# A change to a kernel

A Trainium2 kernel in Tile. Each change is traced through the code before it is run; then its result is given, and at the end why.

## The inputs

From the reference program:

~~~python
D_MODEL = 1024
BATCH = 1
SEQ = 256
DEPTH = 2
GRID_W = 64
CTX_LEN = 256
EPS = 1e-6
N_MOD = 6
A_HEADS = 4
A_HEAD_DIM = 128
A_CHUNK = 128
A_WIDTH = A_HEADS * A_HEAD_DIM
B_HEADS = 4
B_DK = 64
B_DV = 128
B_QK = B_HEADS * B_DK
B_V = B_HEADS * B_DV
B_GATE_RANK = 16
B_GATE_TEMP = 16.0
B_CHUNK = 64
B_COLS = 2 * B_QK + 2 * B_V + 2 * B_GATE_RANK
EVEN_IN = 2 * A_WIDTH + B_COLS
EVEN_OUT = A_WIDTH + B_V
C_HEADS = 16
C_NOPE = 64
C_ROPE = 32
C_VDIM = 64
C_Q_RANK = 256
C_KV_RANK = 256
ODD_SPLITS = (C_Q_RANK, C_KV_RANK, C_ROPE)
ODD_IN = C_Q_RANK + C_KV_RANK + C_ROPE
C_OUT = C_HEADS * C_VDIM
C_SCALE = (C_NOPE + C_ROPE) ** -0.5
Q_BLOCK = 128
ROPE_BASE = 10000.0
FF_HIDDEN = 2816
N_EXPERTS = 8
TOP_K = 2
MOE_HIDDEN = 3584
N_EVEN = (DEPTH + 1) // 2
N_ODD = DEPTH // 2
kernel_name = 'hybrid_dit_gmlp_gla_mla_moe'
~~~

The reference program's inputs, by name, type and shape:

~~~text
x: float32 [1, 256, 1024]
c: float32 [1, 1024]
ctx: float32 [1, 256, 1024]
c_ctx: float32 [1024]
mod_w: float32 [2, 1024, 6144]
mod_b: float32 [2, 6144]
norm_mix_g: float32 [2, 1024]
norm_ffn_g: float32 [2, 1024]
final_g: float32 [1024]
ev_w_in: float32 [1, 1024, 2592]
a_ln_g: float32 [1, 512]
a_ln_b: float32 [1, 512]
a_ws: float32 [1, 4, 128, 128]
a_bs: float32 [1, 4, 128]
b_gate_w: float32 [1, 2, 16, 256]
b_gate_b: float32 [1, 2, 256]
b_norm_g: float32 [1, 128]
ev_w_out: float32 [1, 1024, 1024]
od_w_in: float32 [1, 1024, 544]
c_q_norm_g: float32 [1, 256]
c_w_uq: float32 [1, 256, 1536]
c_kv_norm_g: float32 [1, 256]
c_w_ukv: float32 [1, 256, 2048]
od_w_out: float32 [1, 1024, 1024]
ff_w_gate: float32 [1, 1024, 2816]
ff_w_up: float32 [1, 1024, 2816]
ff_w_down: float32 [1, 2816, 1024]
moe_router: float32 [1, 1024, 8]
moe_w_gate: float32 [1, 8, 1024, 3584]
moe_w_up: float32 [1, 8, 1024, 3584]
moe_w_down: float32 [1, 8, 3584, 1024]
~~~

## The kernel

This version passes the check below. Parts that the changes do not touch are left out, as marked.

~~~python
import numpy as np
from contextlib import ExitStack
import concourse.bass as bass
import concourse.tile as tile
from concourse import mybir
from concourse.masks import make_identity
from concourse._compat import with_exitstack
F = mybir.dt.float32
R = mybir.dt.float32r
I32 = mybir.dt.int32
AF = mybir.ActivationFunctionType
OP = mybir.AluOpType
AX = mybir.AxisListType
P = 128
D = 1024
T = 512
NCTX = 256
KD = D // P
EPS = 1e-6
FF = 2816
E = 8
HID = 3584
HEADS = 16
SCALE = 96.0 ** -0.5
BIG = 1.0e4
C_MODB = 0
C_NMIX = 96
C_NFFN = 112
C_C = 128
C_CCTX = 136
C_FIN = 144
C_GATEB = 152
C_BNORM = 156
C_QN = 157
C_KVN = 159
NCOL = 161
STREAMS = ((0, slice(0, NCTX)), (1, slice(NCTX, T)))
LAT = ((1, slice(0, T - NCTX)),)
@with_exitstack
def hybrid_kernel(ctx: ExitStack, tc: tile.TileContext, A, out, dbg=None, stop=None):
    nc = tc.nc
    v, s, g, pe, sy = nc.vector, nc.scalar, nc.gpsimd, nc.tensor, nc.sync
    cp = ctx.enter_context(tc.tile_pool(name="cp", bufs=1))
    sp = ctx.enter_context(tc.tile_pool(name="sp", bufs=4))
    pools = {"c": cp, "h": ctx.enter_context(tc.tile_pool(name="h", bufs=8))}
    def phase(psum, **tags):
        if "stack" in pools:
            pools["stack"].close()
        st = pools["stack"] = ExitStack()
        for tag, n in psum.items():
            pools[tag] = st.enter_context(tc.tile_pool(name="p_" + tag, bufs=n, space=bass.MemoryType.PSUM))
        for tag, n in tags.items():
            pools[tag] = st.enter_context(tc.tile_pool(name="p_" + tag, bufs=n))
    ctx.callback(lambda: pools["stack"].close())
    def C(shape, name, dt=F):
        return pools["c"].tile(shape, dt, tag=name, name=name)
    def U(name, dt=F, tag="u", n=512):
        return pools[tag].tile([P, n], dt, tag=tag, name=name)
    def HL(name):
        return U(name + "_h", R, "hi", 2048), U(name + "_l", R, "lo", 2048)
    def PS(name, tag="ps"):
        return pools[tag].tile([P, 512], F, tag=tag, name=name)
    def f(t):
        return t.bitcast(F)
    def raw(src, name):
        t = U(name, F, "w", 2048)
        n = 1
        for d in src.shape[1:]:
            n *= d
        tv = t[:, :n]
        if len(src.shape) == 3:
            tv = tv.rearrange("p (k n) -> p k n", k=src.shape[1])
        sy.dma_start(tv, src)
        return t, n
    def piece(src, name):
        t, n = raw(src, name)
        hi, lo = HL(name)
        s.activation(hi[:, :n], t[:, :n], AF.Copy)
        v.tensor_sub(lo[:, :n], t[:, :n], f(hi[:, :n]))
        k = src.shape[1]
        return (hi[:, :n].rearrange("p (k n) -> p k n", k=k),
                lo[:, :n].rearrange("p (k n) -> p k n", k=k))
    def rows(src, k):
        return src.rearrange("(k p) n -> p k n", p=P)
    def split(hi, lo, src):
        s.activation(hi, src, AF.Copy)
        v.tensor_sub(lo, src, f(hi))
    def mm3(o, pairs, start=True, stop=True):
        n = len(pairs)
        for i, (lh, ll, rh, rl) in enumerate(pairs):
            pe.matmul(o, lh, rh, start=start and i == 0, stop=False)
            pe.matmul(o, lh, rl, start=False, stop=False)
            pe.matmul(o, ll, rh, start=False, stop=stop and i == n - 1)
    phase(dict(ps=3, pg=3, px=2), w=3, hi=2, lo=2, u=6, n=16, g=14, ya=4, kz=2, qz=4, sm=2, S=4, e=4)
    cols = C([P, NCOL], "cols")
    sy.dma_start(cols, A["cols"])
    ident = C([P, P], "ident")
# ... lines 98 to 108 left out
    def load_h():
        hs = []
        for k in range(KD):
            t = U(f"h{k}", tag="h")
            sy.dma_start(t, A["hT"][k * P:(k + 1) * P, :])
            hs.append(t)
        return hs
    mc = [C([P, 48, 2], f"mc{l}") for l in range(2)]
# ... lines 117 to 119 left out
        ps = PS(f"mod{l}{G}", "px")
# ... lines 121 to 129 left out
        pt = PS(f"mt{l}{G}", "px")
        for i in range(4):
            pe.transpose(pt[:, i * P:(i + 1) * P], ev[:, i * P:(i + 1) * P], ident)
        src = pt.rearrange("p (i j x) -> p j i x", i=4, j=4)
        b0 = C_MODB + 48 * l + 16 * G
        for st in range(2):
# ... lines 136 to 148 left out
    def step(n=1):
        for _ in range(n):
            while background:
                if next(background[0], "end") != "end":
                    break
                background.pop(0)
    def drain():
        while background:
            step()
    class Rstd:
        def __init__(self, W, n, name, tiles=KD, tag="u", ptag="px", each=False):
            self.W, self.n, self.name, self.tiles, self.tag, self.k, self.each = W, n, name, tiles, tag, 0, each
            self.ps = PS(name + "ss", ptag)
        def add(self, *ts):
            last = self.tiles - 1
            for t in ts:
                q = U(f"{self.name}sq{self.k}", tag=self.tag)
                s.activation(q[:, :self.W], t, AF.Square)
                if self.k == max(0, self.tiles - 3):
                    s.activation(sp.tile([P, 1], F, tag="junk", name=self.name + "junk"), q[:, 0:1], AF.Sqrt)
                if 0 < self.k < last and not self.each:
                    v.tensor_add(q[:, :self.W], q[:, :self.W], self.acc[:, :self.W])
                self.acc = q
                if self.each or self.k >= last - 1:
                    for x in range(self.W // P):
                        c = x + self.k * self.W // P * self.each
                        pe.matmul(self.ps[:, c:c + 1], q[:, x * P:(x + 1) * P], ones[:, 0:1],
                                  start=x == 0 and self.k == (0 if self.each else max(0, last - 1)),
                                  stop=self.k == last and x == self.W // P - 1)
                self.k += 1
        def done(self):
            r = sp.tile([P, 16], F, tag="rstd", name=self.name + "r")
            m = self.W // P * (self.tiles if self.each else 1)
            s.activation(r[:, :m], self.ps[:, :m], AF.Sqrt, bias=epsc, scale=1.0 / self.n)
            v.reciprocal(r[:, :m], r[:, :m])
            return r
    def rstd_cols(tiles, W, n, name, tag="u", each=False):
        acc = Rstd(W, n, name, len(tiles), tag, each=each)
        acc.add(*tiles)
        return acc.done()
    def spread(r, c0, W, name):
        ps = PS(name + "b", "px")
        for x in range(W // P):
            dg = sp.tile([P, P], F, tag="diag", name=f"{name}d{x}")
            v.tensor_scalar(dg, ident, r[:, c0 + x:c0 + x + 1], None, op0=OP.mult)
            pe.matmul(ps[:, x * P:(x + 1) * P], ones, dg, start=True, stop=True)
        return ps
    def rstd_of(tiles, W, n, name, tag="u"):
        return spread(rstd_cols(tiles, W, n, name, tag), 0, W, name)
    def norm_mod(hs, W, streams, a, mcl, sh, name, r):
        r = spread(r, 0, W, name)
        his, los, ts = [], [], []
        def low(k):
            for st, sl in streams:
                v.scalar_tensor_tensor(los[k][:, sl], ts[k][:, sl], mcl[:, sh + k, st:st + 1], f(his[k][:, sl]),
                                       op0=OP.add, op1=OP.subtract)
# ... lines 205 to 217 left out
        return his, los
    def residual(k, ps, mcl, gi, streams, hs):
        for st, sl in streams:
            v.scalar_tensor_tensor(hs[k][:, sl], ps[:, sl], mcl[:, gi + k, st:st + 1], hs[k][:, sl],
                                   op0=OP.mult, op1=OP.add)
    w_in = A["ev_w_in"][0]
    def w_in_piece(c0, n, name):
        return piece(rows(w_in[:, c0:c0 + n], KD), name)
    first = mod_steps(0, 0)
    for _ in range(4):
# ... lines 228 to 230 left out
    for _ in first:
# ... lines 232 to 236 left out
    def proj_T(c0, n, name, pre=None):
        for j in range(0, n, 256):
            m = min(256, n - j)
            wh, wl = pre or w_in_piece(c0 + j, m, f"{name}{j}")
            step(2)
            for cc in range(0, m, P):
                ps = PS(f"{name}ps{j + cc}")
                mm3(ps, [(wh[:, k, cc:cc + P], wl[:, k, cc:cc + P], nh[k], nl[k]) for k in range(KD)])
                yield (j + cc) // P, ps
    def proj_tok(c0, name):
        for j in range(2):
            wh, wl = w_in_piece(c0 + 256 * j, 256, f"{name}{j}")
            step(2)
            for tp in range(2):
                ps = PS(f"{name}ps{j}{tp}")
                for t in range(2):
                    tt = slice((2 * tp + t) * P, (2 * tp + t + 1) * P)
                    o = ps[:, 256 * t:256 * (t + 1)]
                    mm3(o, [(nh[k][:, tt], nl[k][:, tt], wh[:, k], wl[:, k]) for k in range(KD)])
                    yield 2 * tp + t, slice(256 * j, 256 * (j + 1)), o
# ... lines 257 to 285 left out
    for _, ps in proj_T(2464, 128, "gf", wgf):
        s.activation(gft, ps, AF.Copy)
    DP = [(d, p) for d in range(2) for p in range(2)]
    z4, a4 = U("z4", F, "kz", 2048), U("a4", F, "kz", 2048)
    for i, (d, p) in enumerate(DP):
        ps = PS(f"lg{d}{p}", "pg")
# ... lines 292 to 306 left out
    for p, ps in proj_T(1280, 256, "kx", wk):
        kt[p] = U(f"k{p}", tag="g")
        s.activation(kt[p], ps, AF.Copy)
    for p, ps in proj_T(1024, 256, "qx"):
# ... lines 311 to 313 left out
    for t, cc, ps in proj_tok(1536, "vx"):
# ... lines 315 to 318 left out
    for p in range(2):
        ki, S = {}, {}
        for d in range(2):
# ... lines 322 to 330 left out
            decay = sp.tile([P, 8], F, tag="decay", name=f"dec{d}{p}")
# ... lines 332 to 391 left out
    for hd, ps in proj_T(2048, 512, "rx"):
# ... lines 393 to 401 left out
    for t, nm in ((lng, "a_ln_g"), (lnb, "a_ln_b"), (bsb, "a_bs")):
        a = A[nm]
        sy.dma_start(t, bass.AP(tensor=a.tensor, offset=a.offset, ap=[[0, P], [1, 512]]))
# ... lines 405 to 409 left out
    for t, cc, ps in proj_tok(512, "zv"):
# ... lines 411 to 421 left out
    for hd, ps in proj_T(0, 512, "ux"):
# ... lines 423 to 434 left out
    yh, yl = [], []
# ... lines 436 to 439 left out
    if dbg:
        dbg("yh", [f(t) for t in yh])
    def out_proj(w, xh, xl, W, mcl, gi, streams, hs, name, after=None):
        for j in range(4):
            wh, wl = piece(rows(w[:, 256 * j:256 * (j + 1)], KD), f"{name}{j}")
            for cc in range(2):
                ps = PS(f"{name}p{j}{cc}")
                mm3(ps[:, :W], [(wh[:, k, P * cc:P * (cc + 1)], wl[:, k, P * cc:P * (cc + 1)],
                                 xh[k][:, :W], xl[k][:, :W]) for k in range(KD)])
                residual(2 * j + cc, ps, mcl, gi, streams, hs)
                if after:
                    after(2 * j + cc)
# ... lines 452 to 458 left out
    phase(dict(ps=6, px=2), n=16, u=20, pad=14, w=4, hi=3, lo=3)
    def ff_piece(i, which):
        return piece(rows(A["ff_w_" + which][0, :, 256 * i:256 * (i + 1)], KD), f"f{which}{i}")
    pre = [ff_piece(0, "gate"), ff_piece(0, "up")]
    nh, nl = norm_mod(h, T, STREAMS, affn[0], mc[0], 24, "m0", r)
    NF = FF // 256
    def ff_down(i, act):
        wh, wl = piece(A["ff_w_down"][0, 256 * i:256 * (i + 1), :].rearrange("(f p) d -> p f d", p=P), f"fd{i}")
        for k in range(KD):
            ps = PS(f"fdp{i}{k}")
            cc = slice(k * P, (k + 1) * P)
            mm3(ps, [(wh[:, j, cc], wl[:, j, cc], act[j][0], act[j][1]) for j in range(2)])
            residual(k, ps, mc[0], 40, STREAMS, h)
    prev = None
# ... lines 473 to 492 left out
        prev = (i, act)
# ... lines 494 to 501 left out
    phase(dict(ps=3, sc=2, pt=2, px=1), hi=2, lo=2, o=8, u=5, w=3, n=16, vv=9, kh=5, ph=7, pr=4, lr=9)
    hl = [t[:, NCTX:] for t in h]
    NQ = T - NCTX
    w_in1 = A["od_w_in"][0]
    def swap(dst, src):
        for a in range(2):
            g.tensor_copy(dst[..., :, a, :], src[..., :, 1 - a, :])
# ... lines 509 to 536 left out
        res = []
# ... lines 538 to 550 left out
    ps = PS("krp")
# ... lines 552 to 558 left out
    def two(ap):
        return ap[:, None, NCTX:].to_broadcast([ap.shape[0], 2, NQ])
# ... lines 561 to 573 left out
        res = []
# ... lines 575 to 590 left out
    def up_weights(half):
        t, n = raw(rows(A["c_w_ukv"][0, :, 1024 * half:1024 * (half + 1)], 2), f"wkv{half}")
        tv = t.rearrange("p (k h s c) -> p k s h c", k=2, h=8, s=2)
        eh, el = [x.rearrange("p (k s h c) -> p k s h c", k=2, s=2, h=8) for x in HL(f"wkv{half}")]
        for k in range(2):
            s.activation(eh[:, k], tv[:, k], AF.Copy)
            v.tensor_sub(el[:, k], tv[:, k], f(eh[:, k]))
        return eh, el
    def values(half, eh, el):
        vs = []
        for tt in range(4):
            ps = PS(f"vp{half}{tt}")
            sl = slice(tt * P, (tt + 1) * P)
            mm3(ps, [(ckv[k][0][:, sl], ckv[k][1][:, sl], eh[:, k, 1], el[:, k, 1]) for k in range(2)])
            vh, vl = U(f"vh{half}{tt}", R, "vv"), U(f"vl{half}{tt}", R, "vv")
            split(vh, vl, ps)
            vs.append((vh, vl))
        return vs
    def scores(half, pr, Q, eh, el):
        ps = PS(f"kp{half}{pr}")
        mm3(ps, [(eh[:, k, 0, 2 * pr:2 * pr + 2], el[:, k, 0, 2 * pr:2 * pr + 2], ckv[k][0], ckv[k][1])
                 for k in range(2)])
        res = []
        for j in range(2):
            kh, kl = U(f"kh{half}{pr}{j}", R, "kh"), U(f"kl{half}{pr}{j}", R, "kh")
            split(kh[0:64], kl[0:64], ps[64 * j:64 * j + 64])
            g.tensor_copy(kh[64:96], f(krH[64:96]))
            g.tensor_copy(kl[64:96], f(krL[64:96]))
            for qq in range(2):
                q0 = NQ * j + P * qq
                nm = f"{half}{pr}{j}{qq}"
                sc = PS("sc" + nm, "sc")
                mm3(sc, [(Q[0][0:96, q0:q0 + P], Q[1][0:96, q0:q0 + P], kh[0:96], kl[0:96])])
                mx = sp.tile([P, 1], F, tag="mx", name="mx" + nm)
                v.reduce_max(mx, sc, axis=AX.X)
                v.tensor_scalar(mx, mx, -SCALE, None, op0=OP.mult)
                e = U("pr" + nm, tag="pr")
                sm_ = sp.tile([P, 1], F, tag="sum", name="sum" + nm)
                s.activation(e, sc, AF.Exp, bias=mx, scale=SCALE, accum_out=sm_)
                dg = sp.tile([P, P], F, tag="diag", name="dg" + nm)
                v.reciprocal(sm_, sm_)
                v.tensor_scalar(dg, ident, sm_, None, op0=OP.mult)
                res.append((e, dg))
        return res
    def attend(half, pr, probs, vs, oh, ol):
        pts = []
        for j in range(2):
            for xp in range(2):
                nm = f"{half}{pr}{j}{xp}"
                ps = PS("pt" + nm, "pt")
                for x in range(2):
                    for qq in range(2):
                        e, dg = probs[2 * j + qq]
                        c = (2 * xp + x) * P
                        pe.matmul(ps[:, NQ * x + P * qq:NQ * x + P * (qq + 1)], e[:, c:c + P], dg,
                                  start=True, stop=True)
                ph, pl = U("ph" + nm, R, "ph"), U("pl" + nm, R, "ph")
                split(ph, pl, ps)
                for x in range(2):
                    xs = slice(NQ * x, NQ * (x + 1))
                    pts.append((ph[:, xs], pl[:, xs]))
        o = PS(f"o{half}{pr}")
        c = slice(P * pr, P * (pr + 1))
        for j in range(2):
            mm3(o[:, NQ * j:NQ * (j + 1)],
                [(vs[x][0][:, c], vs[x][1][:, c], pts[4 * j + x][0], pts[4 * j + x][1]) for x in range(4)])
        for j in range(2):
            hs = slice(64 * j, 64 * j + 64)
            split(oh[hs], ol[hs], o[hs, NQ * j:NQ * (j + 1)])
    oh, ol = [], []
    for i in range(4):
        a, b = U(f"oTh{i}", R, "o"), U(f"oTl{i}", R, "o")
        for c in range(2):
            oh.append(a[:, NQ * c:NQ * (c + 1)])
            ol.append(b[:, NQ * c:NQ * (c + 1)])
    prev = None
    qs = [queries(half) for half in range(2)]
    for half in range(2):
        eh, el = up_weights(half)
        vs = None
        for pr in range(4):
            probs = scores(half, pr, qs[half][pr], eh, el)
            if prev is not None:
                attend(*prev)
            if vs is None:
                vs = values(half, eh, el)
            prev = (half, pr, probs, vs, oh[4 * half + pr], ol[4 * half + pr])
    attend(*prev)
    rw, rwa = C([P, KD, E], "rw"), C([P, KD, E], "rwa")
    sy.dma_start(rw, A["moe_router"][0].rearrange("(k p) e -> p k e", p=P))
    rws = C([P, E, KD], "rws")
    v.tensor_tensor(rwa, rw, affn[1][:, :, 1:2].to_broadcast([P, KD, E]), op=OP.mult)
    v.tensor_tensor(rws.rearrange("p e k -> p k e"), rw, mc[1][:, 24:32, 1:2].to_broadcast([P, KD, E]), op=OP.mult)
    rwsum = C([P, E], "rwsum")
    v.reduce_sum(rwsum, rws, axis=AX.X)
    psl = PS("rlog", "sc")
    pe.matmul(psl[:, 2 * E:3 * E], ones, rwsum, start=True, stop=True)
    lg0 = C([P, E], "lg0")
    v.tensor_copy(lg0, psl[:, 2 * E:3 * E])
    m1 = Rstd(NQ, D, "m1", ptag="pt")
    def after(k):
        m1.add(hl[k])
    out_proj(A["od_w_out"][0], oh, ol, NQ, mc[1], 16, LAT, hl, "wo1", after)
    for k in range(KD):
        for tt in range(2):
            pe.matmul(psl[:, E * tt:E * (tt + 1)], hl[k][:, tt * P:(tt + 1) * P], rwa[:, k],
                      start=k == tt == 0, stop=k == KD - 1 and tt == 1)
    if dbg:
        dbg("h_mix1", h)
    if stop == "mix1":
        return
    r = m1.done()
    lg = C([P, 2, E], "lg")
    for tt in range(2):
        v.scalar_tensor_tensor(lg[:, tt], psl[:, E * tt:E * (tt + 1)], r[:, tt:tt + 1], lg0, op0=OP.mult, op1=OP.add)
    phase(dict(ps=4, py=2, px=2), x=9, a=7, mt=8, s=7, y=6, pad=1, c=1, hi=3, lo=3, w=6)
    wg, wu, wd = A["moe_w_gate"], A["moe_w_up"], A["moe_w_down"]
    NB = HID // 512
    XC = 32
    def up_piece(w, e, b, half, name):
        src = w[0, e, 512 * half:512 * (half + 1), 512 * b:512 * (b + 1)]
        if len(src.shape) == 3:
            return src.rearrange("a (k p) n -> p (a k) n", p=P)
        return src.rearrange("(k p) n -> p k n", p=P)
    def down_piece(e, r0):
        src = wd[0, e, r0:r0 + 256, :]
        if len(src.shape) == 3:
            return src.rearrange("a (k p) n -> p (a k) n", p=P)
        return src.rearrange("(k p) n -> p k n", p=P)
    def split_piece(t, n, k, name):
        hi, lo = HL(name)
        s.activation(hi[:, :n], t[:, :n], AF.Copy)
        v.tensor_sub(lo[:, :n], t[:, :n], f(hi[:, :n]))
        return [x[:, :n].rearrange("p (k n) -> p k n", k=k) for x in (t, hi, lo)]
    r = spread(r, 0, NQ, "m1")
    mf = []
    for k in range(KD):
        t = U(f"mf{k}", tag="x")
        v.scalar_tensor_tensor(t[:, :NQ], hl[k], affn[1][:, k, 1:2], r[:, :NQ], op0=OP.mult, op1=OP.mult)
        s.activation(t[:, :NQ], t[:, :NQ], AF.Identity, bias=mc[1][:, 24 + k, 1:2])
        mf.append(t)
    def iota_of(shape, name, pattern, base=0, mult=0):
        t = C(shape, name)
        g.iota(t, pattern=pattern, base=base, channel_multiplier=mult, allow_small_or_imprecise_dtypes=True)
        return t
    iota = iota_of([P, 2 * P], "iota", [[1, 2 * P]])
    iotax = iota_of([P, 4, XC], "iotax", [[0, 4], [1, XC]], base=P)
    ie = iota_of([P, E], "ie", [[1, E]])
    pref = iota_of([P, 2, E], "pref", [[0, 2], [-1, E]], base=8)
    tri = C([P, P], "tri")
    g.memset(tri, 1.0)
    g.affine_select(tri, tri, pattern=[[1, P]], compare_op=OP.is_gt, fill=0.0, base=0, channel_multiplier=-1)
    quarter = C([P, 4], "quarter")
    g.memset(quarter, 0.0)
    for q in range(4):
        g.memset(quarter[32 * q:32 * q + 32, q:q + 1], 1.0)
    mth, mtl = [[None] * 2 for _ in range(2)], [[None] * 2 for _ in range(2)]
    for tt in range(2):
        for half in range(2):
            pt = PS(f"mtp{tt}{half}", "px")
            for x in range(4):
                pe.transpose(pt[:, x * P:(x + 1) * P], mf[4 * half + x][:, tt * P:(tt + 1) * P], ident)
            a, b = U(f"mth{tt}{half}", R, "mt"), U(f"mtl{tt}{half}", R, "mt")
            split(a, b, pt)
            mth[half][tt], mtl[half][tt] = a, b
    def bc(x, shape):
        return x.to_broadcast(shape)
    oneh, top = [], []
    for r_ in range(2):
        mx = C([P, 2, 1], f"top{r_}")
        v.reduce_max(mx[:, :, 0], lg, axis=AX.X)
        eq = C([P, 2, E], f"oh{r_}")
        v.tensor_tensor(eq, lg, bc(mx, [P, 2, E]), op=OP.is_equal)
        v.tensor_mul(eq, eq, pref)
        one = C([P, 2, 1], f"first{r_}")
        v.reduce_max(one[:, :, 0], eq, axis=AX.X)
        v.tensor_tensor(eq, pref, bc(one, [P, 2, E]), op=OP.is_equal)
        if r_ == 0:
            v.scalar_tensor_tensor(lg, eq, -3.0e38, lg, op0=OP.mult, op1=OP.add)
        oneh.append(eq)
        top.append(mx)
    sel = C([P, 2, E], "sel")
    v.tensor_add(sel, oneh[0], oneh[1])
    pcnt = ps = PS("rank")
    pe.matmul(ps[:, 0:E], tri, sel[:, 0], start=True, stop=True)
    pe.matmul(ps[:, E:2 * E], tri, sel[:, 1], start=True, stop=False)
    pe.matmul(ps[:, E:2 * E], ones, sel[:, 0], start=False, stop=True)
    pe.matmul(ps[:, 2 * E:3 * E], ones, sel[:, 0], start=True, stop=False)
    pe.matmul(ps[:, 2 * E:3 * E], ones, sel[:, 1], start=False, stop=True)
    rg = C([P, 2, 2, E], "rg")
    rank, gates = rg[:, 0], rg[:, 1]
    v.tensor_scalar(rank, sel, -BIG, BIG, op0=OP.mult, op1=OP.add)
    v.tensor_add(rank, rank, ps[:, :2 * E].rearrange("p (t e) -> p t e", t=2))
    e2 = C([P, 2, 1], "e2")
    v.tensor_sub(e2, top[1], top[0])
    s.activation(e2, e2, AF.Exp)
    w1 = C([P, 2, 1], "w1")
    v.tensor_scalar(w1, e2, 1.0, None, op0=OP.add)
    v.reciprocal(w1, w1)
    v.tensor_mul(e2, e2, w1)
    v.tensor_tensor(gates, oneh[0], bc(w1, [P, 2, E]), op=OP.mult)
    gt2 = C([P, 2, E], "gt2")
    v.tensor_tensor(gt2, oneh[1], bc(e2, [P, 2, E]), op=OP.mult)
    v.tensor_add(gates, gates, gt2)
    def select(rk, gt, s0, name, more=False):
        def one(places, nm):
            st = U(nm + "s", R, "s")
            sl = [st[:, tt * P:(tt + 1) * P] for tt in range(2)]
            pt = PS(nm + "st", "px")
            for tt in range(2):
                v.tensor_scalar(sl[tt], places, rk[tt], None, op0=OP.is_equal)
                pe.transpose(pt[:, tt * P:(tt + 1) * P], f(sl[tt]), ident)
            for tt in range(2):
                pe.matmul(pt[:, NQ:NQ + 1], f(sl[tt]), gt[tt], start=(tt == 0), stop=(tt == 1))
            gs = sp.tile([P, 1], F, tag="gs", name=nm + "gs")
            v.tensor_copy(gs, pt[:, NQ:NQ + 1])
            return sl, pt, gs
        sl, pt, gs = one(iota[:, s0:s0 + P], name)
        slT = U(name + "sT", R, "s")
        v.tensor_copy(slT[:, :NQ], pt[:, :NQ])
        res = dict(sl=sl, slT=slT, gs=gs, name=name, more=more)
        if more:
            sx, pt, gsx = one(iotax.rearrange("p a b -> p (a b)"), name + "x")
            sxT = []
            for q in range(4):
                if q % 2 == 0:
                    t = U(f"{name}sxT{q}", R, "s")
                sxT.append(t[:, NQ * (q % 2):NQ * (q % 2 + 1)])
                v.tensor_scalar(sxT[q], pt[:, :NQ], quarter[:, q:q + 1], None, op0=OP.mult)
            res.update(sx=sx, sxT=sxT, gsx=gsx)
        return res
    def gather(ga):
        name, sl = ga["name"], ga["sl"]
        xh, xl = ga["x"] = [], []
        for half in range(2):
            for src, dst, nm in ((mth, xh, "xh"), (mtl, xl, "xl")):
                ps = PS(f"{name}{nm}p{half}", "px")
                for x in range(4):
                    for tt in range(2):
                        pe.matmul(ps[:, x * P:(x + 1) * P], src[half][tt][:, x * P:(x + 1) * P], sl[tt],
                                  start=(tt == 0), stop=(tt == 1))
                t = U(f"{name}{nm}{half}", R, "x")
                if nm == "xh":
                    s.activation(t, ps, AF.Copy)
                else:
                    v.tensor_copy(t, ps)
                dst.extend(t[:, x * P:(x + 1) * P] for x in range(4))
        if ga["more"]:
            ps = PS(name + "xx", "px")
            for k in range(KD):
                for i in range(4):
                    src = (mth, mtl)[i // 2][k // 4][i % 2]
                    pe.matmul(ps[:, XC * k:XC * (k + 1)], src[:, (k % 4) * P:(k % 4 + 1) * P],
                              ga["sx"][i % 2][:, :XC], start=(i == 0), stop=(i == 3))
            ga["xx"] = U(name + "xxs", tag="x")
            v.tensor_copy(ga["xx"][:, :XC * KD], ps[:, :XC * KD])
        return ga
    def quarters(o, lhs, w, first, last):
        for q in range(4):
            pe.matmul(o[32 * q:32 * q + 32], lhs, w[q], start=first, stop=last)
    def expert(e, ga, between={}):
        (xh, xl), name, more = ga["x"], ga["name"], ga["more"]
        py = [PS(f"{name}y{x}", "py") for x in range(2)]
        if more:
            xx, pyx = ga["xx"], PS(name + "yx")
        def down(b, ah, al, ax):
            for half in range(2):
                raw_, n = raw(down_piece(e, 512 * b + 256 * half), f"{name}d{b}{half}")
                wf, wh, wl = split_piece(raw_, n, 2, f"{name}d{b}{half}")
                for j in range(2):
                    c = 2 * half + j
                    cs = slice(c * P, (c + 1) * P)
                    first, last = b == 0 and c == 0, b == NB - 1 and c == 3
                    for x in range(2):
                        xs = slice(512 * x, 512 * (x + 1))
                        mm3(py[x], [(ah[:, cs], al[:, cs], wh[:, j, xs], wl[:, j, xs])], start=first, stop=last)
                    if more:
                        quarters(pyx[:, :NQ], ax[:, XC * c:XC * (c + 1)],
                                 [wf[:, j, 256 * q:256 * (q + 1)] for q in range(4)], first, last)
        prev = None
        for b in range(NB):
            if b in between:
                between[b]()
            pss = []
            if more:
                px = PS(f"{name}px{b}")
            for i, (w, nm) in enumerate(((wg, "g"), (wu, "u"))):
                ps = PS(f"{name}{nm}p{b}")
                for half in range(2):
                    raw_, n = raw(up_piece(w, e, b, half, nm), f"{name}{nm}{b}{half}")
                    wf, wh, wl = split_piece(raw_, n, 4, f"{name}{nm}{b}{half}")
                    mm3(ps, [(xh[4 * half + k], xl[4 * half + k], wh[:, k], wl[:, k]) for k in range(4)],
                        start=(half == 0), stop=(half == 1))
                    if more:
                        for k in range(4):
                            kk = 4 * half + k
                            quarters(px[:, P * i:P * (i + 1)], xx[:, XC * kk:XC * (kk + 1)],
                                     [wf[:, k, P * q:P * (q + 1)] for q in range(4)], kk == 0, kk == KD - 1)
                pss.append(ps)
            a = U(f"{name}a{b}", tag="a")
            s.activation(a, pss[0], AF.Silu)
            v.tensor_mul(a, a, pss[1])
            ax = None
            if more:
                a2 = U(f"{name}a2{b}", tag="a")
                s.activation(a2[:, :P], px[:, :P], AF.Silu)
                v.tensor_mul(a2[:, :P], a2[:, :P], px[:, P:2 * P])
            if prev is not None:
                down(*prev)
            pt = PS(f"{name}at{b}", "px")
            for x in range(4):
                pe.transpose(pt[:, x * P:(x + 1) * P], a[:, x * P:(x + 1) * P], ident)
            ah, al = U(f"{name}ah{b}", R, "a"), U(f"{name}al{b}", R, "a")
            split(ah, al, pt)
            if more:
                pt = PS(f"{name}xt{b}", "px")
                pe.transpose(pt[:, :P], a2[:, :P], ident)
                ax = U(f"{name}ax{b}", tag="a")
                v.tensor_copy(ax[:, :P], pt[:, :P])
            prev = (b, ah, al, ax)
        down(*prev)
        yh_, yl_ = [], []
        for x in range(2):
            y = U(f"{name}yf{x}", tag="a")
            v.tensor_scalar(y, py[x], ga["gs"], None, op0=OP.mult)
            a, b = U(f"{name}yh{x}", R, "y"), U(f"{name}yl{x}", R, "y")
            split(a, b, y)
            yh_.append(a)
            yl_.append(b)
        if more:
            y = U(f"{name}yfx", tag="a")
            v.tensor_scalar(y[:, :NQ], pyx[:, :NQ], ga["gsx"], None, op0=OP.mult)
            yxh, yxl = U(f"{name}yxh", R, "y"), U(f"{name}yxl", R, "y")
            split(yxh[:, :NQ], yxl[:, :NQ], y[:, :NQ])
        ga["y"] = yh_, yl_
        if more:
            ga["yx"] = yxh, yxl
    def scatter(ga):
        (yh_, yl_), slT, name, more = ga["y"], ga["slT"], ga["name"], ga["more"]
        if more:
            (yxh, yxl), sxT = ga["yx"], ga["sxT"]
        for k in range(KD):
            ps = PS(f"{name}sc{k}", "px")
            cs = slice((k % 4) * P, (k % 4 + 1) * P)
            ops = [(yh_[k // 4][:, cs], slT[:, :NQ]), (yl_[k // 4][:, cs], slT[:, :NQ])]
            if more:
                cx = slice((k % 2) * P, (k % 2 + 1) * P)
                ops += [(yxh[:, cx], sxT[k // 2]), (yxl[:, cx], sxT[k // 2])]
            for i, (l_, r_) in enumerate(ops):
                pe.matmul(ps[:, :NQ], l_, r_, start=(i == 0), stop=(i == len(ops) - 1))
            residual(k, ps, mc[1], 40, LAT, hl)
    def columns(i):
        src, c = (rg, 0) if i == 0 else (rgo, i - 1)
        return [[src[:, x, tt, c:c + 1] for tt in range(2)] for x in range(2)]
    gat = {0: gather(select(*columns(0), 0, "e0"))}
    NO = E - 1
    cnt, key = C([P, E], "cnt"), C([P, E], "key")
    v.tensor_copy(cnt, pcnt[:, 2 * E:3 * E])
    v.scalar_tensor_tensor(key, cnt, 8.0, ie, op0=OP.mult, op1=OP.subtract)
    v.memset(key[:, 0:1], -100.0)
    gtr, pos = C([P, E, E], "gtr"), C([P, E], "pos")
    v.tensor_tensor(gtr, bc(key[:, None, :], [P, E, E]), bc(key[:, :, None], [P, E, E]), op=OP.is_gt)
    v.reduce_sum(pos, gtr, axis=AX.X)
    oho = C([P, NO, E], "oho")
    v.tensor_tensor(oho, bc(pos[:, None, :], [P, NO, E]), bc(ie[:, :NO, None], [P, NO, E]), op=OP.is_equal)
    pick = C([P, NO, E], "pick")
    idx, cnts = C([P, NO], "idx"), C([P, NO], "cnts")
    for src, dst in ((ie, idx), (cnt, cnts)):
        v.tensor_tensor(pick, oho, bc(src[:, None, :], [P, NO, E]), op=OP.mult)
        v.reduce_sum(dst, pick, axis=AX.X)
    idxi = C([P, NO], "idxi", I32)
    v.tensor_copy(idxi, idx)
    rgo = C([P, 2, 2, NO], "rgo")
    for x in range(2):
        for tt in range(2):
            v.tensor_tensor(pick, oho, bc(rg[:, x, tt][:, None, :], [P, NO, E]), op=OP.mult)
            v.reduce_sum(rgo[:, x, tt], pick, axis=AX.X)
    lens, over = C([P, 4], "lens"), C([P, 5], "over")
    v.tensor_copy(lens[:, 0:1], cnt[:, 0:1])
    v.tensor_copy(lens[:, 2:4], cnts[:, 1:3])
    v.tensor_scalar(lens[:, 1:2], cnts[:, 0:1], -float(XC), None, op0=OP.add)
    v.tensor_scalar(over[:, 0:4], lens, float(P), None, op0=OP.is_gt)
    v.reduce_max(over[:, 4:5], over[:, 0:4], axis=AX.X)
    overi = C([P, 5], "overi", I32)
    v.tensor_copy(overi, over)
    for i in range(E):
        if i == 0:
            er = 0
        else:
            er = bass.ds(nc.values_load(idxi[0:1, i - 1:i], engines=(mybir.EngineType.SP,), min_val=1, max_val=E - 1,
                                        skip_runtime_bounds_check_because="it is a sum of one of 1 .. 7"), 1)
        between = {}
        if i:
            between[1] = lambda: scatter(gat[i - 1])
        if i < E - 1:
            def ahead():
                gat[i + 1] = select(*columns(i + 1), 0, f"e{i + 1}", more=(i == 0))
            between[2] = ahead
            between[5] = lambda: gather(gat[i + 1])
        expert(er, gat[i], between)
    scatter(gat[E - 1])
    some = nc.values_load(overi[0:1, 4:5], min_val=0, max_val=1)
    with tc.If(some == 1):
        cre = C([P, 2, 2, 4], "cre")
        cidx = C([P, 4], "cidx", I32)
        v.tensor_copy(cre[:, :, :, 1:4], rgo[:, :, :, 0:3])
        v.tensor_copy(cre[:, :, :, 0:1], rg[:, :, :, 0:1])
        v.tensor_scalar(cre[:, 0, :, 1:2], cre[:, 0, :, 1:2], -float(XC), None, op0=OP.add)
        v.memset(cidx, 0)
        v.tensor_copy(cidx[:, 1:4], idxi[:, 0:3])
        with tc.For_i(0, 4, 1) as i:
            cur = C([P, 2, 2, 1], "cur")
            for x in range(2):
                v.tensor_copy(cur[:, x], cre[:, x, :, bass.ds(i, 1)])
            er = nc.values_load(cidx[0:1, bass.ds(i, 1)], engines=(mybir.EngineType.SP,), min_val=0, max_val=E - 1,
                                skip_runtime_bounds_check_because="it is 0 or a sum of one of 1 .. 7")
            ga = gather(select([cur[:, 0, tt] for tt in range(2)], [cur[:, 1, tt] for tt in range(2)], P, "x"))
            expert(bass.ds(er, 1), ga)
            scatter(ga)
    r = rstd_of(hl, NQ, D, "fin", "x")
    for k in range(KD):
        t = U(f"out{k}", tag="a")
        v.scalar_tensor_tensor(t[:, :NQ], hl[k], cols[:, C_FIN + k:C_FIN + k + 1], r[:, :NQ],
                               op0=OP.mult, op1=OP.mult)
        sy.dma_start(out[k * P:(k + 1) * P, :], t[:, :NQ])
def _rope_table():
    pos = np.arange(T - NCTX)
    inv = (10000.0 ** (-np.arange(0, 16, 2, dtype=np.float32) / np.float32(16))).astype(np.float32)
    tab = np.zeros((64, T), np.float32)
    tab[:32] = 1.0
    for grp, p in enumerate((pos // 64, pos % 64)):
        ang = (p.astype(np.float32)[None, :] * inv[:, None]).astype(np.float32)
        r0 = 16 * grp
# ... lines 1024 to 1028 left out
_DIRECT = ["mod_w", "a_ln_g", "a_ln_b", "a_bs", "b_gate_w", "ev_w_in", "ev_w_out", "od_w_in", "c_w_uq",
           "c_w_ukv", "od_w_out", "ff_w_gate", "ff_w_up", "ff_w_down", "moe_router", "moe_w_gate",
           "moe_w_up", "moe_w_down"]
def _layout(inputs):
    a = {n: np.ascontiguousarray(inputs[n]) for n in _DIRECT}
    a["hT"] = np.ascontiguousarray(np.concatenate([np.asarray(inputs["ctx"])[0].T, np.asarray(inputs["x"])[0].T], axis=1))
    a["wsT"] = np.ascontiguousarray(np.swapaxes(np.asarray(inputs["a_ws"])[0], 1, 2))
    vecs = ["mod_b", "norm_mix_g", "norm_ffn_g", "c", "c_ctx", "final_g", "b_gate_b", "b_norm_g", "c_q_norm_g", "c_kv_norm_g"]
    a["cols"] = np.ascontiguousarray(np.concatenate([np.asarray(inputs[n]).reshape(-1, P) for n in vecs], axis=0).T)
    a["rope"] = _rope_table()
    return a
def kernel(**inputs):
    import concourse.bacc as _bacc
    import concourse.tile as _tile
    from concourse.bass_utils import run_bass_kernel_spmd as _run
    nc = _bacc.Bacc("TRN2", target_bir_lowering=False, num_devices=1)
    arrays, aps = {}, {}
    for name, a in _layout(inputs).items():
        arrays[f"in_{name}_dram"] = a
        aps[name] = nc.dram_tensor(f"in_{name}_dram", a.shape, mybir.dt.from_np(a.dtype), kind="ExternalInput").ap()
    out = nc.dram_tensor("out_0_dram", (D, T - NCTX), F, kind="ExternalOutput").ap()
    with _tile.TileContext(nc) as tc:
        hybrid_kernel(tc, aps, out)
    r = _run(nc, [arrays], core_ids=[0])
# ... lines 1053 to 1055 left out
~~~

## The check

Each version is built for the chip and then run in the instruction-level simulator with its race detector on. The run must end, and the outputs must be finite and agree with the reference within bounds. A version can fail by a data race, a semaphore race, a deadlock, NaN or inf, wrong values, a read of memory that it has not written, or a refusal by the build. The simulator fills memory that was never written with NaN and refuses most reads of bytes that still belong to an earlier tile. Tile gives a tile its slot at its first write; tiles of one tag take their slots in the order in which the code first writes them, while other ready work may be reordered; a deadlock over slots is found when the kernel is built.

## Change 1, to the kernel above

~~~diff
--- before.py
+++ after.py
@@ -688,13 +688,16 @@
     lg0 = C([P, E], "lg0")
     v.tensor_copy(lg0, psl[:, 2 * E:3 * E])
     m1 = Rstd(NQ, D, "m1", ptag="pt")
-    def after(k):
-        m1.add(hl[k])
-    out_proj(A["od_w_out"][0], oh, ol, NQ, mc[1], 16, LAT, hl, "wo1", after)
-    for k in range(KD):
+    def logits(k):
         for tt in range(2):
             pe.matmul(psl[:, E * tt:E * (tt + 1)], hl[k][:, tt * P:(tt + 1) * P], rwa[:, k],
                       start=k == tt == 0, stop=k == KD - 1 and tt == 1)
+    def after(k):
+        m1.add(hl[k])
+        if k:
+            logits(k - 1)
+    out_proj(A["od_w_out"][0], oh, ol, NQ, mc[1], 16, LAT, hl, "wo1", after)
+    logits(KD - 1)
     if dbg:
         dbg("h_mix1", h)
     if stop == "mix1":
@@ -703,10 +706,11 @@
     lg = C([P, 2, E], "lg")
     for tt in range(2):
         v.scalar_tensor_tensor(lg[:, tt], psl[:, E * tt:E * (tt + 1)], r[:, tt:tt + 1], lg0, op0=OP.mult, op1=OP.add)
-    phase(dict(ps=4, py=2, px=2), x=9, a=7, mt=8, s=7, y=6, pad=1, c=1, hi=3, lo=3, w=6)
+    phase(dict(py=2, px=1, pyx=1, pys=1, ps=3), x=10, a=6, b=6, mt=8, s=6, y=7, c=1, hi=3, lo=3, w=6)
     wg, wu, wd = A["moe_w_gate"], A["moe_w_up"], A["moe_w_down"]
     NB = HID // 512
     XC = 32
+    SC = 64
     def up_piece(w, e, b, half, name):
         src = w[0, e, 512 * half:512 * (half + 1), 512 * b:512 * (b + 1)]
         if len(src.shape) == 3:
@@ -733,8 +737,9 @@
         t = C(shape, name)
         g.iota(t, pattern=pattern, base=base, channel_multiplier=mult, allow_small_or_imprecise_dtypes=True)
         return t
-    iota = iota_of([P, 2 * P], "iota", [[1, 2 * P]])
+    iota = iota_of([P, P], "iota", [[1, P]])
     iotax = iota_of([P, 4, XC], "iotax", [[0, 4], [1, XC]], base=P)
+    iotas = iota_of([P, 2, SC], "iotas", [[0, 2], [1, SC]])
     ie = iota_of([P, E], "ie", [[1, E]])
     pref = iota_of([P, 2, E], "pref", [[0, 2], [-1, E]], base=8)
     tri = C([P, P], "tri")
@@ -792,10 +797,11 @@
     gt2 = C([P, 2, E], "gt2")
     v.tensor_tensor(gt2, oneh[1], bc(e2, [P, 2, E]), op=OP.mult)
     v.tensor_add(gates, gates, gt2)
-    def select(rk, gt, s0, name, more=False):
+    def select(rk, gt, name, kind="full"):
         def one(places, nm):
             st = U(nm + "s", R, "s")
             sl = [st[:, tt * P:(tt + 1) * P] for tt in range(2)]
+            rest = st[:, NQ:]
             pt = PS(nm + "st", "px")
             for tt in range(2):
                 v.tensor_scalar(sl[tt], places, rk[tt], None, op0=OP.is_equal)
@@ -804,23 +810,35 @@
                 pe.matmul(pt[:, NQ:NQ + 1], f(sl[tt]), gt[tt], start=(tt == 0), stop=(tt == 1))
             gs = sp.tile([P, 1], F, tag="gs", name=nm + "gs")
             v.tensor_copy(gs, pt[:, NQ:NQ + 1])
-            return sl, pt, gs
-        sl, pt, gs = one(iota[:, s0:s0 + P], name)
-        slT = U(name + "sT", R, "s")
-        v.tensor_copy(slT[:, :NQ], pt[:, :NQ])
-        res = dict(sl=sl, slT=slT, gs=gs, name=name, more=more)
+            return sl, pt, gs, rest
+        short = kind == "short"
+        sl, pt, gs, slT = one(iotas.rearrange("p a b -> p (a b)") if short else iota, name)
+        v.tensor_copy(slT, pt[:, :NQ])
+        more = kind == "more"
+        res = dict(sl=sl, slT=slT, gs=gs, name=name, more=more, short=short)
         if more:
-            sx, pt, gsx = one(iotax.rearrange("p a b -> p (a b)"), name + "x")
-            sxT = []
+            sx, pt, gsx, rest = one(iotax.rearrange("p a b -> p (a b)"), name + "x")
+            t = U(f"{name}sxTa", R, "s"), U(f"{name}sxTb", R, "s")
+            sxT = [rest, t[0][:, :NQ], t[0][:, NQ:], t[1][:, :NQ]]
             for q in range(4):
-                if q % 2 == 0:
-                    t = U(f"{name}sxT{q}", R, "s")
-                sxT.append(t[:, NQ * (q % 2):NQ * (q % 2 + 1)])
                 v.tensor_scalar(sxT[q], pt[:, :NQ], quarter[:, q:q + 1], None, op0=OP.mult)
             res.update(sx=sx, sxT=sxT, gsx=gsx)
         return res
     def gather(ga):
         name, sl = ga["name"], ga["sl"]
+        def plain(sel_, n):
+            ps = PS(name + "xp", "px")
+            for k in range(KD):
+                for i in range(4):
+                    src = (mth, mtl)[i // 2][k // 4][i % 2]
+                    pe.matmul(ps[:, n * k:n * (k + 1)], src[:, (k % 4) * P:(k % 4 + 1) * P],
+                              sel_[i % 2][:, :n], start=(i == 0), stop=(i == 3))
+            t = U(name + "xx", tag="x")
+            v.tensor_copy(t[:, :n * KD], ps[:, :n * KD])
+            return t
+        if ga["short"]:
+            ga["xx"] = plain(sl, SC)
+            return ga
         xh, xl = ga["x"] = [], []
         for half in range(2):
             for src, dst, nm in ((mth, xh, "xh"), (mtl, xl, "xl")):
@@ -836,23 +854,59 @@
                     v.tensor_copy(t, ps)
                 dst.extend(t[:, x * P:(x + 1) * P] for x in range(4))
         if ga["more"]:
-            ps = PS(name + "xx", "px")
-            for k in range(KD):
-                for i in range(4):
-                    src = (mth, mtl)[i // 2][k // 4][i % 2]
-                    pe.matmul(ps[:, XC * k:XC * (k + 1)], src[:, (k % 4) * P:(k % 4 + 1) * P],
-                              ga["sx"][i % 2][:, :XC], start=(i == 0), stop=(i == 3))
-            ga["xx"] = U(name + "xxs", tag="x")
-            v.tensor_copy(ga["xx"][:, :XC * KD], ps[:, :XC * KD])
+            ga["xx"] = plain(ga["sx"], XC)
         return ga
     def quarters(o, lhs, w, first, last):
         for q in range(4):
             pe.matmul(o[32 * q:32 * q + 32], lhs, w[q], start=first, stop=last)
-    def expert(e, ga, between={}):
+    def short_expert(e, ga):
+        xx, name = ga["xx"], ga["name"]
+        py = PS(name + "y", "pys")
+        def halves(o, lhs, w, n, first, last):
+            for q in range(2):
+                pe.matmul(o[SC * q:SC * (q + 1)], lhs, w[:, n * q:n * (q + 1)], start=first, stop=last)
+        def down(b, at):
+            for half in range(2):
+                t, n = raw(down_piece(e, 512 * b + 256 * half), f"{name}d{b}{half}")
+                wf = t.rearrange("p (k n) -> p k n", k=2)
+                for j in range(2):
+                    c = 2 * half + j
+                    halves(py, at[:, P * j + SC * half:P * j + SC * (half + 1)], wf[:, j], 512,
+                           b == 0 and c == 0, b == NB - 1 and c == 3)
+        prev = None
+        for b in range(NB):
+            ps = PS(f"{name}p{b}")
+            for i, (w, nm) in enumerate(((wg, "g"), (wu, "u"))):
+                for half in range(2):
+                    t, n = raw(up_piece(w, e, b, half, nm), f"{name}{nm}{b}{half}")
+                    wf = t.rearrange("p (k n) -> p k n", k=4)
+                    for k in range(4):
+                        kk = 4 * half + k
+                        halves(ps[:, 256 * i:256 * (i + 1)], xx[:, SC * kk:SC * (kk + 1)], wf[:, k], 256,
+                               kk == 0, kk == KD - 1)
+            a = U(f"{name}a{b}", tag="b", n=256)
+            s.activation(a, ps[:, :256], AF.Silu)
+            v.tensor_mul(a, a, ps[:, 256:])
+            if prev is not None:
+                down(*prev)
+            pt = PS(f"{name}at{b}", "px")
+            for j in range(2):
+                pe.transpose(pt[:, j * P:(j + 1) * P], a[:, j * P:(j + 1) * P], ident)
+            at = U(f"{name}t{b}", tag="b", n=256)
+            v.tensor_copy(at, pt[:, :256])
+            prev = (b, at)
+            yield
+        down(*prev)
+        y = U(f"{name}yf", tag="a")
+        v.tensor_scalar(y, py, ga["gs"], None, op0=OP.mult)
+        ga["y"] = U(f"{name}yh", R, "y"), U(f"{name}yl", R, "y")
+        split(*ga["y"], y)
+        yield
+    def expert(e, ga):
         (xh, xl), name, more = ga["x"], ga["name"], ga["more"]
         py = [PS(f"{name}y{x}", "py") for x in range(2)]
         if more:
-            xx, pyx = ga["xx"], PS(name + "yx")
+            xx, pyx = ga["xx"], PS(name + "yx", "pyx")
         def down(b, ah, al, ax):
             for half in range(2):
                 raw_, n = raw(down_piece(e, 512 * b + 256 * half), f"{name}d{b}{half}")
@@ -869,8 +923,6 @@
                                  [wf[:, j, 256 * q:256 * (q + 1)] for q in range(4)], first, last)
         prev = None
         for b in range(NB):
-            if b in between:
-                between[b]()
             pss = []
             if more:
                 px = PS(f"{name}px{b}")
@@ -892,7 +944,7 @@
             v.tensor_mul(a, a, pss[1])
             ax = None
             if more:
-                a2 = U(f"{name}a2{b}", tag="a")
+                a2 = U(f"{name}a2{b}", tag="b", n=256)
                 s.activation(a2[:, :P], px[:, :P], AF.Silu)
                 v.tensor_mul(a2[:, :P], a2[:, :P], px[:, P:2 * P])
             if prev is not None:
@@ -905,9 +957,10 @@
             if more:
                 pt = PS(f"{name}xt{b}", "px")
                 pe.transpose(pt[:, :P], a2[:, :P], ident)
-                ax = U(f"{name}ax{b}", tag="a")
+                ax = U(f"{name}ax{b}", tag="b", n=256)
                 v.tensor_copy(ax[:, :P], pt[:, :P])
             prev = (b, ah, al, ax)
+            yield
         down(*prev)
         yh_, yl_ = [], []
         for x in range(2):
@@ -920,19 +973,25 @@
         if more:
             y = U(f"{name}yfx", tag="a")
             v.tensor_scalar(y[:, :NQ], pyx[:, :NQ], ga["gsx"], None, op0=OP.mult)
-            yxh, yxl = U(f"{name}yxh", R, "y"), U(f"{name}yxl", R, "y")
-            split(yxh[:, :NQ], yxl[:, :NQ], y[:, :NQ])
+            t = U(f"{name}yx", R, "y")
+            yxh, yxl = t[:, :NQ], t[:, NQ:]
+            split(yxh, yxl, y[:, :NQ])
         ga["y"] = yh_, yl_
         if more:
             ga["yx"] = yxh, yxl
+        yield
     def scatter(ga):
-        (yh_, yl_), slT, name, more = ga["y"], ga["slT"], ga["name"], ga["more"]
+        (yh_, yl_), slT, name, more, short = ga["y"], ga["slT"], ga["name"], ga["more"], ga["short"]
         if more:
             (yxh, yxl), sxT = ga["yx"], ga["sxT"]
         for k in range(KD):
             ps = PS(f"{name}sc{k}", "px")
             cs = slice((k % 4) * P, (k % 4 + 1) * P)
-            ops = [(yh_[k // 4][:, cs], slT[:, :NQ]), (yl_[k // 4][:, cs], slT[:, :NQ])]
+            if short:
+                hs = slice(SC * (k // 4), SC * (k // 4 + 1))
+                ops = [(yh_[hs, cs], slT[hs]), (yl_[hs, cs], slT[hs])]
+            else:
+                ops = [(yh_[k // 4][:, cs], slT), (yl_[k // 4][:, cs], slT)]
             if more:
                 cx = slice((k % 2) * P, (k % 2 + 1) * P)
                 ops += [(yxh[:, cx], sxT[k // 2]), (yxl[:, cx], sxT[k // 2])]
@@ -942,7 +1001,10 @@
     def columns(i):
         src, c = (rg, 0) if i == 0 else (rgo, i - 1)
         return [[src[:, x, tt, c:c + 1] for tt in range(2)] for x in range(2)]
-    gat = {0: gather(select(*columns(0), 0, "e0"))}
+    PLAN = [[(0, "full")], [(1, "more"), (7, "short")], [(2, "full")], [(6, "short")], [(3, "full")],
+            [(4, "full")], [(5, "short")]]
+    PLACES = dict(full=P, more=P + XC, short=SC)
+    gat = {0: gather(select(*columns(0), "e0"))}
     NO = E - 1
     cnt, key = C([P, E], "cnt"), C([P, E], "key")
     v.tensor_copy(cnt, pcnt[:, 2 * E:3 * E])
@@ -965,48 +1027,58 @@
         for tt in range(2):
             v.tensor_tensor(pick, oho, bc(rg[:, x, tt][:, None, :], [P, NO, E]), op=OP.mult)
             v.reduce_sum(rgo[:, x, tt], pick, axis=AX.X)
-    lens, over = C([P, 4], "lens"), C([P, 5], "over")
-    v.tensor_copy(lens[:, 0:1], cnt[:, 0:1])
-    v.tensor_copy(lens[:, 2:4], cnts[:, 1:3])
-    v.tensor_scalar(lens[:, 1:2], cnts[:, 0:1], -float(XC), None, op0=OP.add)
-    v.tensor_scalar(over[:, 0:4], lens, float(P), None, op0=OP.is_gt)
-    v.reduce_max(over[:, 4:5], over[:, 0:4], axis=AX.X)
-    overi = C([P, 5], "overi", I32)
+    over = C([P, E + 1], "over")
+    v.tensor_copy(over[:, 0:1], cnt[:, 0:1])
+    v.tensor_copy(over[:, 1:E], cnts)
+    for i, kind in sum(PLAN, []):
+        v.tensor_scalar(over[:, i:i + 1], over[:, i:i + 1], float(PLACES[kind]), None, op0=OP.is_gt)
+    v.reduce_max(over[:, E:E + 1], over[:, 0:E], axis=AX.X)
+    overi = C([P, E + 1], "overi", I32)
     v.tensor_copy(overi, over)
-    for i in range(E):
+    def place(i):
         if i == 0:
-            er = 0
-        else:
-            er = bass.ds(nc.values_load(idxi[0:1, i - 1:i], engines=(mybir.EngineType.SP,), min_val=1, max_val=E - 1,
-                                        skip_runtime_bounds_check_because="it is a sum of one of 1 .. 7"), 1)
+            return 0
+        return bass.ds(nc.values_load(idxi[0:1, i - 1:i], engines=(mybir.EngineType.SP,), min_val=1, max_val=E - 1,
+                                      skip_runtime_bounds_check_because="it is a sum of one of 1 .. 7"), 1)
+    def run(steps, between={}):
+        for b in range(NB + 1):
+            for what in between.get(b, []):
+                what()
+            for st in steps:
+                next(st)
+    for n, now in enumerate(PLAN):
         between = {}
-        if i:
-            between[1] = lambda: scatter(gat[i - 1])
-        if i < E - 1:
-            def ahead():
-                gat[i + 1] = select(*columns(i + 1), 0, f"e{i + 1}", more=(i == 0))
-            between[2] = ahead
-            between[5] = lambda: gather(gat[i + 1])
-        expert(er, gat[i], between)
-    scatter(gat[E - 1])
-    some = nc.values_load(overi[0:1, 4:5], min_val=0, max_val=1)
+        if n:
+            between[1] = [lambda i=i: scatter(gat[i]) for i, _ in PLAN[n - 1]]
+        if n < len(PLAN) - 1:
+            def ahead(i, kind):
+                gat[i] = select(*columns(i), f"e{i}", kind)
+            between[2] = [lambda x=x: ahead(*x) for x in PLAN[n + 1]]
+            between[5] = [lambda i=i: gather(gat[i]) for i, _ in PLAN[n + 1]]
+        run([(short_expert if kind == "short" else expert)(place(i), gat[i]) for i, kind in now], between)
+    for i, _ in now:
+        scatter(gat[i])
+    some = nc.values_load(overi[0:1, E:E + 1], min_val=0, max_val=1)
     with tc.If(some == 1):
-        cre = C([P, 2, 2, 4], "cre")
-        cidx = C([P, 4], "cidx", I32)
-        v.tensor_copy(cre[:, :, :, 1:4], rgo[:, :, :, 0:3])
+        cre = C([P, 2, 2, E], "cre")
+        cidx = C([P, E], "cidx", I32)
+        v.tensor_copy(cre[:, :, :, 1:E], rgo)
         v.tensor_copy(cre[:, :, :, 0:1], rg[:, :, :, 0:1])
-        v.tensor_scalar(cre[:, 0, :, 1:2], cre[:, 0, :, 1:2], -float(XC), None, op0=OP.add)
+        for i, kind in sum(PLAN, []):
+            v.tensor_scalar(cre[:, 0, :, i:i + 1], cre[:, 0, :, i:i + 1], -float(PLACES[kind]), None, op0=OP.add)
         v.memset(cidx, 0)
-        v.tensor_copy(cidx[:, 1:4], idxi[:, 0:3])
-        with tc.For_i(0, 4, 1) as i:
-            cur = C([P, 2, 2, 1], "cur")
-            for x in range(2):
-                v.tensor_copy(cur[:, x], cre[:, x, :, bass.ds(i, 1)])
-            er = nc.values_load(cidx[0:1, bass.ds(i, 1)], engines=(mybir.EngineType.SP,), min_val=0, max_val=E - 1,
-                                skip_runtime_bounds_check_because="it is 0 or a sum of one of 1 .. 7")
-            ga = gather(select([cur[:, 0, tt] for tt in range(2)], [cur[:, 1, tt] for tt in range(2)], P, "x"))
-            expert(bass.ds(er, 1), ga)
-            scatter(ga)
+        v.tensor_copy(cidx[:, 1:E], idxi)
+        with tc.For_i(0, E, 1) as i:
+            longer = nc.values_load(overi[0:1, bass.ds(i, 1)], min_val=0, max_val=1)
+            with tc.If(longer == 1):
+                cur = C([P, 2, 2, 1], "cur")
+                for x in range(2):
+                    v.tensor_copy(cur[:, x], cre[:, x, :, bass.ds(i, 1)])
+                er = nc.values_load(cidx[0:1, bass.ds(i, 1)], engines=(mybir.EngineType.SP,), min_val=0, max_val=E - 1,
+                                    skip_runtime_bounds_check_because="it is 0 or a sum of one of 1 .. 7")
+                ga = gather(select([cur[:, 0, tt] for tt in range(2)], [cur[:, 1, tt] for tt in range(2)], "x"))
+                run([expert(bass.ds(er, 1), ga)])
+                scatter(ga)
     r = rstd_of(hl, NQ, D, "fin", "x")
     for k in range(KD):
         t = U(f"out{k}", tag="a")
~~~

### Trace

**1. Hunks in order.**
- Router logits: the `psl` matmuls move into `after`, one tile late, with `logits(KD - 1)` last.
- Phase: PSUM becomes py 2, px 1, pyx 1, pys 1, ps 3. SBUF tags become x 10, a 6, b 6 (new, 256 wide), s 6, y 7.
- `iota` shrinks to 128 columns; `iotas` [P,2,64] is new.
- `select`: `slT` moves into the second half of `st`; the four `sxT` use `rest` and two tiles.
- `gather`: `plain` replaces the xx block and also serves short experts.
- `short_expert` is new; `expert` becomes a generator; `yxh`/`yxl` share a tile.
- `scatter` gains K=64 operands.
- `PLAN`, `over` [P,9], `run`, and a fallback of 8 trips with an inner `If`.

**2. Do the logits read finished rows, with the right flags?** At k=1, `logits(0)` reads `hl[0]`, whose `residual` came one call earlier; at k=7, `logits(6)`; then `logits(7)`. `rwa` is written before `out_proj`. `start=k == tt == 0` fires once, clearing the bank's bits. The first tt=1 matmul then finds clear bits and overwrites, as the Trainium skill's PSUM page says. The finished columns 2E:3E lose bits, not data. `m1.ps` sits in another bank (tag pt). Closed.

**3. PSUM slots.** 2+1+1+1+3 = 8 banks. With px=1, does any code hold two px tiles? In `one`, `pt` is read by `gs` and `slT` before the second `one` writes. In `expert`, `at{b}` is consumed by `split` before `xt{b}`. `Rstd.done` reads its bank before `spread` writes. `gather` and `scatter` evacuate each tile before the next. No overlap.
Tag ps: "more" holds g, `px{b}` and u, three slots; `a` and `a2` release them with no need of a fourth. The short `p{b}` then waits only for those reads. `pcnt` holds one slot until `cnt` is copied, before any expert starts. pyx and pys have one user at a time (7, then 6, then 5).

**4. SBUF slots by hand.**
- x: e0 has 4; at b=5, expert 1 takes 4+1 and expert 7 takes 1, total 10. Next round: 6 live plus 4 for expert 2, total 10.
- s: e0 has 1; expert 1 takes st, sx st, sxTa, sxTb; expert 7 takes 1: total 6. After `scatter(gat[0])` at b=1, expert 2's select returns to 6.
- y: round 1 ends with 5+2 = 7, e0's four having been scattered at b=1.
- gs, four buffers in `sp`: e0, e1, e1x, e7 = 4. In round 1, e0's gs was last read at its end, so e2 fits.
- b: per combined step a2, ax, short a, short t. With six, in code order short `a` of step 0 is already transposed before `a2` of step 2 is written, and `t0` has been used by `down` in step 1 before `ax` of step 2. Fits.
- a: previous ah, al, plus a, ah, al is at most 5; fits 6.

The counts are exact in four tags, but in code order none exceeds its buffers.

**5. Space.** The 2 KiB tags x, a, mt, s, y stay at 37 tiles; b adds 6 KiB; w, hi, lo stay at 12 tiles of 8 KiB. That is 74+6+96 = 176 KiB, plus h 16 KiB = 192 KiB, plus about 4 KiB of c. The attention phase's tags, at 2 KiB for the narrow ones, make 182+16 = 198 KiB beside the same cp and sp. The low_rank and queries lines are left out, so that total is not exact; the new phase looks no larger.

**6. Generator counts.** NB=7: seven yields in the loop and one after y gives 8 = `range(NB + 1)`. The lambdas bind `i=i` and `x=x`. `now` after the loop is `[(5, "short")]`, which is scattered. `ga["x"]` is set by `gather` at b=5, before the next round's first `next`. For a short expert `ga["xx"]` is likewise set.

**7. Short layout.** `sl` repeats places 0..63 twice, so `slT` and `gs` repeat in rows 64–127. `plain` fills 64·8 = 512 columns, one bank. `halves` writes rows 64q+slot with hidden 256q+n. Transposing block j puts hidden 256q+128j at columns 128j+64q. `down` takes `at[:, P * j + SC * half: ...]` with weight rows 256half+128j: chunk c = 2half+j agrees. Output rows 64q hold model columns 512q onward, and `scatter` takes `hs` from k//4 with cs from k%4: correct at k=0, 3, 4 and 7.

**8. Does the shared bank break accumulation?** Gate and up share `ps`. At i=1, kk=0, the start clears bits in quadrants where gate has finished; data stays. The q=0 and q=1 groups occupy different quadrant pairs, hence are independent. `plain` finishes each k group before the next start.

**9. Row tiles.** The tensor page's 64-row operands: `yh_[hs, cs]` and `slT[hs]` both start at 0 or both at 64, legal positions. A collision from different row tiles in one bank would need k=3 and k=4 in flight together in px; `residual(3)` must read before k=4 first writes the single slot. Both ops within a k share one row tile. Closed by px=1.

**10. Types and first reads.** `st`, `slT`, `sxT`, yh and yl are written as R by vector or scalar instructions before their matmuls. xx, at and wf are all F. `rest` is unused only for "x" extras where sxT[0] does not apply. Each raw tile has all 2048 columns loaded. Vector multiplies take one PSUM input.

**11. Overflow.** `over` columns 0..7 come from `cnt` and `cnts`; PLAN visits all eight indices; column 8 is the maximum. The fallback subtracts the capacity from ranks; unselected ranks stay near 1e4. Coverage: full 256, more 288, short 192; index 5 is fifth largest of seven, so at most 102 of 512. `cidx` and `cre` are wholly written. Is the inner `If` safe? It holds whole tile lifetimes from `cur` to `scatter`, and `longer` reads `overi`, written before the loop. The builder's treatment of an `If` within `For_i` with a dynamic load on all engines is not shown by the printed lines; this remains the residual risk.

**12. Weighing.** No line yields a fault. The riskiest new access is `slT[hs]` with `yh_[hs, cs]` at partition 64 into the single px bank; the read in `residual(k, ps, ...)` orders each reuse. Exact-fit tags and the nested branch leave some doubt. The forecast is a pass.

Verdict before the run: it passes the check (chance of passing: 79 in 100).

### Result

The version passed the check.

## Why change 1 passed

A near version deadlocked:

~~~text
DeadlockException: Deadlock detected!
Tile e7sT_7378 (needed by I-7379, InstTensorCopy from kernel.py::816) is waiting for a slot of tag 's' of pool 'p_s' (bufs=7); all of that tag's slots are held by e0sT_7041, e1sT_7350, e1s_7340, e1sxT0_7362, e1sxT2_7365, e1xs_7352, e7s_7368.
Tile e0at2_7493 (needed by I-7494, InstMatmult from kernel.py::956) is waiting for a slot of tag 'px' of pool 'p_px' (bufs=1); all of that tag's slots are held by e7st_7369.
Tile e0u41_h_7682 (needed by I-7684, InstActivation from kernel.py::726) is waiting for a slot of tag 'hi' of pool 'p_hi' (bufs=3); all of that tag's slots are held by e0d20_h_7581, e0d21_h_7599, e0u40_h_7664.
[cut]
~~~

From that version to this one (the hunks that bear on the fault; 6 others are left out):

~~~diff
--- before.py
+++ after.py
@@ -707,5 +707,5 @@
     for tt in range(2):
         v.scalar_tensor_tensor(lg[:, tt], psl[:, E * tt:E * (tt + 1)], r[:, tt:tt + 1], lg0, op0=OP.mult, op1=OP.add)
-    phase(dict(py=2, px=1, pyx=1, pys=1, ps=3), x=9, a=7, mt=8, s=7, y=6, pad=1, c=1, hi=3, lo=3, w=6)
+    phase(dict(py=2, px=1, pyx=1, pys=1, ps=3), x=10, a=6, b=6, mt=8, s=6, y=7, c=1, hi=3, lo=3, w=6)
     wg, wu, wd = A["moe_w_gate"], A["moe_w_up"], A["moe_w_down"]
     NB = HID // 512
@@ -802,4 +802,5 @@
             st = U(nm + "s", R, "s")
             sl = [st[:, tt * P:(tt + 1) * P] for tt in range(2)]
+            rest = st[:, NQ:]
             pt = PS(nm + "st", "px")
             for tt in range(2):
@@ -810,18 +811,15 @@
             gs = sp.tile([P, 1], F, tag="gs", name=nm + "gs")
             v.tensor_copy(gs, pt[:, NQ:NQ + 1])
-            return sl, pt, gs
+            return sl, pt, gs, rest
         short = kind == "short"
-        sl, pt, gs = one(iotas.rearrange("p a b -> p (a b)") if short else iota, name)
-        slT = U(name + "sT", R, "s")
-        v.tensor_copy(slT[:, :NQ], pt[:, :NQ])
+        sl, pt, gs, slT = one(iotas.rearrange("p a b -> p (a b)") if short else iota, name)
+        v.tensor_copy(slT, pt[:, :NQ])
         more = kind == "more"
         res = dict(sl=sl, slT=slT, gs=gs, name=name, more=more, short=short)
         if more:
-            sx, pt, gsx = one(iotax.rearrange("p a b -> p (a b)"), name + "x")
-            sxT = []
+            sx, pt, gsx, rest = one(iotax.rearrange("p a b -> p (a b)"), name + "x")
+            t = U(f"{name}sxTa", R, "s"), U(f"{name}sxTb", R, "s")
+            sxT = [rest, t[0][:, :NQ], t[0][:, NQ:], t[1][:, :NQ]]
             for q in range(4):
-                if q % 2 == 0:
-                    t = U(f"{name}sxT{q}", R, "s")
-                sxT.append(t[:, NQ * (q % 2):NQ * (q % 2 + 1)])
                 v.tensor_scalar(sxT[q], pt[:, :NQ], quarter[:, q:q + 1], None, op0=OP.mult)
             res.update(sx=sx, sxT=sxT, gsx=gsx)
~~~

The deciding place is tag `s`, cut to `s=6` while two experts are selected ahead of `e0`'s scatter. `between[2]` of round 0 selects experts 1 and 7, but `e0`'s transposed selection is read by `scatter(gat[0])` only in round 1.

Two lines keep this right. `sl, pt, gs, slT = one(...)` puts `slT` in the upper half of `st`, and `sxT = [rest, t[0][:, :NQ], t[0][:, NQ:], t[1][:, :NQ]]` needs two more tiles. Live at `e7`'s select are one for `e0`, four for `e1` and one for `e7`, which is exactly 6.

The near version used `slT = U(name + "sT", R, "s")`. Its demand was `e0sT`, five for `e1` (`e1s`, `e1sT`, `e1xs`, `e1sxT0`, `e1sxT2`), `e7s` and `e7sT`: 8 tiles in 7 slots. The message lists those seven holders, with `e7sT` waiting. Its `InstTensorCopy` had to read `e7st`, which held the only `px` bank, so `e0at2` waited too. Expert 0 could not finish, so the scatter that frees `e0sT` was never reached.

The rule is that a tile holds its slot until its last access; it comes from the Tile pool, and the message shows it. The near version's likely shortfalls in `x` (10 needed, 9 given) and `y` (8 needed, 6 given, if its `yxh` and `yxl` were still two tiles as in the first kernel) are inferred, since its lines there are left out; they were not run separately.

On a chip. No chip run of this version is shown, and a pass in the simulator leaves that open.

The trace in hindsight. Step 4 decided it: its counts for `x` (10), `s` (6), `y` (7) and `gs` (4) all recount correctly. Step 10 is false in "`rest` is unused only for "x" extras where sxT[0] does not apply": `rest` is used in both calls, as `slT` in the first and as `sxT[0]` in the second. Step 12 ranked `slT[hs]` as the riskiest access, while the near version broke on slots. The result settles the exact-fit slots, the inexact space total of step 5 and, for the build, step 11's doubt over the inner `If`. Nothing printed shows whether that branch was taken. Step 5 leaned on left-out lines and said so.

To carry over. When selections for several experts are issued ahead of the scatter that frees an earlier one, count every live tile per tag in first-write order, including those held until that later scatter, against the pool's `bufs`.
